# SBUF re-layout of the hybrid decoder: offset split-weight buffers for the weight-stationary groups, with small scan and constant tensors moved to make room

A Trainium2 kernel in raw Bass, reviewed for correctness before it was run.

## The reference

~~~python
import jax, jax.numpy as jnp
from jax import lax
import numpy as np
D_MODEL = 2048
BATCH = 1
SEQ = 256
DEPTH = 2
HEAD_DIM = 64
ATTN_WIDTH = D_MODEL // 2
N_Q_HEADS = ATTN_WIDTH // HEAD_DIM
N_KV_HEADS = N_Q_HEADS // 4
Q_PER_KV = N_Q_HEADS // N_KV_HEADS
KV_WIDTH = N_KV_HEADS * HEAD_DIM
WINDOW = 128
ATTN_BLOCK = 128
SSM_WIDTH = D_MODEL - ATTN_WIDTH
SSM_HEAD_DIM = 64
SSM_HEADS = SSM_WIDTH // SSM_HEAD_DIM
SSM_GROUPS = 4
HEADS_PER_GROUP = SSM_HEADS // SSM_GROUPS
D_STATE = 128
CONV_WIDTH = 4
CHUNK = 128
CONV_CH = SSM_WIDTH + 2 * SSM_GROUPS * D_STATE
MIX_WIDTH = ATTN_WIDTH + SSM_WIDTH
SPLIT_SIZES = (ATTN_WIDTH, KV_WIDTH, KV_WIDTH, SSM_WIDTH, CONV_CH, SSM_HEADS)
IN_PROJ_WIDTH = sum(SPLIT_SIZES)
SPLIT_POINTS = tuple(int(s) for s in np.cumsum(SPLIT_SIZES)[:-1])
D_FF = ((8 * D_MODEL // 3 + 255) // 256) * 256
EPS = 1e-6
DT_MIN = 0.001
DT_MAX = 0.1
kernel_name = 'hybrid_swa_sink_mamba2_parallel_heads'
def rms_norm(x, w):
    xf = x.astype(jnp.float32)
    y = xf * lax.rsqrt(jnp.mean(xf * xf, axis=-1, keepdims=True) + EPS)
    return (y * w.astype(jnp.float32)).astype(x.dtype)
def alibi_slopes():
    h = np.arange(1, N_Q_HEADS + 1, dtype=np.float32)
    return jnp.asarray(np.power(np.float32(2.0), -8.0 * h / N_Q_HEADS), jnp.float32)
def sliding_window_attention(q, k, v, q_norm_w, k_norm_w, sinks):
    b, L = q.shape[0], q.shape[1]
    nb = L // ATTN_BLOCK
    q = rms_norm(q, q_norm_w)
    k = rms_norm(k, k_norm_w)
    qb = q.reshape(b, nb, ATTN_BLOCK, N_KV_HEADS, Q_PER_KV, HEAD_DIM)
    def band(t):
        tb = t.reshape(b, nb, ATTN_BLOCK, N_KV_HEADS, HEAD_DIM)
        prev = jnp.pad(tb, ((0, 0), (1, 0), (0, 0), (0, 0), (0, 0)))[:, :-1]
        return jnp.concatenate([prev, tb], axis=2)
    kb, vb = band(k), band(v)
    scores = jnp.einsum('bnqhgd,bnkhd->bnhgqk', qb, kb,
                        preferred_element_type=jnp.float32) * (HEAD_DIM ** -0.5)
    r = jnp.arange(ATTN_BLOCK)[:, None]
    j = jnp.arange(2 * ATTN_BLOCK)[None, :]
    dist = ATTN_BLOCK + r - j
    key_pos = (jnp.arange(nb)[:, None, None] - 1) * ATTN_BLOCK + j[None]
    valid = (dist >= 0)[None] & (dist < WINDOW)[None] & (key_pos >= 0)
    slopes = alibi_slopes().reshape(N_KV_HEADS, Q_PER_KV)
    bias = -slopes[:, :, None, None] * dist.astype(jnp.float32)
    scores = jnp.where(valid[None, :, None, None], scores + bias, -jnp.inf)
    sink = sinks.astype(jnp.float32).reshape(N_KV_HEADS, Q_PER_KV)[None, None, :, :, None, None]
    m = jnp.maximum(jnp.max(scores, axis=-1, keepdims=True), sink)
    p = jnp.exp(scores - m)
    probs = p / (jnp.sum(p, axis=-1, keepdims=True) + jnp.exp(sink - m))
    out = jnp.einsum('bnhgqk,bnkhd->bnqhgd', probs.astype(vb.dtype), vb)
    return out.reshape(b, L, ATTN_WIDTH)
def causal_depthwise_conv(u, w, bias):
    out = lax.conv_general_dilated(u, w[:, None, :], window_strides=(1,),
                                   padding=[(CONV_WIDTH - 1, 0)],
                                   dimension_numbers=('NWC', 'WIO', 'NWC'),
                                   feature_group_count=u.shape[-1])
    return out + bias
def ssd_chunked(xs, dt, a, bm, cm):
    b, L = xs.shape[0], xs.shape[1]
    nc = L // CHUNK
    x = xs.reshape(b, nc, CHUNK, SSM_GROUPS, HEADS_PER_GROUP, SSM_HEAD_DIM)
    dtc = dt.reshape(b, nc, CHUNK, SSM_GROUPS, HEADS_PER_GROUP)
    bc = bm.reshape(b, nc, CHUNK, SSM_GROUPS, D_STATE)
    cc = cm.reshape(b, nc, CHUNK, SSM_GROUPS, D_STATE)
    cum = jnp.cumsum(dtc * a.reshape(SSM_GROUPS, HEADS_PER_GROUP), axis=2)
    xdt = x * dtc[..., None]
    cum_t = jnp.moveaxis(cum, 2, -1)
    seg = cum_t[..., :, None] - cum_t[..., None, :]
    causal = jnp.tril(jnp.ones((CHUNK, CHUNK), dtype=bool))
    decay = jnp.exp(jnp.where(causal, seg, -jnp.inf))
    cb = jnp.einsum('bclgn,bcsgn->bcgls', cc, bc)
    y_diag = jnp.einsum('bcgkls,bcsgkp->bclgkp', cb[:, :, :, None] * decay, xdt)
    decay_to_end = jnp.exp(cum[:, :, -1:] - cum)
    states = jnp.einsum('bclgn,bclgk,bclgkp->bcgkpn', bc, decay_to_end, xdt)
    chunk_decay = jnp.exp(cum[:, :, -1])
    def step(h, inp):
        s_c, d_c = inp
        return h * d_c[..., None, None] + s_c, h
    init = jnp.zeros((b, SSM_GROUPS, HEADS_PER_GROUP, SSM_HEAD_DIM, D_STATE), states.dtype)
    _, prev = lax.scan(step, init, (jnp.moveaxis(states, 1, 0), jnp.moveaxis(chunk_decay, 1, 0)))
    prev = jnp.moveaxis(prev, 0, 1)
    y_off = jnp.einsum('bclgn,bcgkpn,bclgk->bclgkp', cc, prev, jnp.exp(cum))
    return (y_diag + y_off).reshape(b, L, SSM_HEADS, SSM_HEAD_DIM)
def mamba2_mixer(z, xbc, dt_raw, conv_w, conv_b, dt_bias, a_log, d_skip, norm_w):
    b, L = z.shape[0], z.shape[1]
    xbc = jax.nn.silu(causal_depthwise_conv(xbc, conv_w, conv_b)).astype(jnp.float32)
    xs = xbc[..., :SSM_WIDTH].reshape(b, L, SSM_HEADS, SSM_HEAD_DIM)
    bm = xbc[..., SSM_WIDTH:SSM_WIDTH + SSM_GROUPS * D_STATE].reshape(b, L, SSM_GROUPS, D_STATE)
    cm = xbc[..., SSM_WIDTH + SSM_GROUPS * D_STATE:].reshape(b, L, SSM_GROUPS, D_STATE)
    dt = jax.nn.softplus(dt_raw.astype(jnp.float32) + dt_bias.astype(jnp.float32))
    a = -jnp.exp(a_log.astype(jnp.float32))
    y = ssd_chunked(xs, dt, a, bm, cm) + d_skip.astype(jnp.float32)[:, None] * xs
    g = (y.reshape(b, L, SSM_WIDTH) * jax.nn.silu(z.astype(jnp.float32)))
    g = g.reshape(b, L, SSM_GROUPS, SSM_WIDTH // SSM_GROUPS)
    g = g * lax.rsqrt(jnp.mean(g * g, axis=-1, keepdims=True) + EPS)
    g = g.reshape(b, L, SSM_WIDTH) * norm_w.astype(jnp.float32)
    return g.astype(z.dtype)
def setup_inputs(seed: int = 0) -> dict:
    key = jax.random.key(seed)
    ks = jax.random.split(key, 20)
    f32 = jnp.float32
    def nrm(k, shape, scale):
        return jax.random.normal(k, shape, f32) * scale
    log_dt = jax.random.uniform(ks[9], (DEPTH, SSM_HEADS), f32,
                                float(np.log(DT_MIN)), float(np.log(DT_MAX)))
    dt0 = jnp.exp(log_dt)
    dt_bias = dt0 + jnp.log(-jnp.expm1(-dt0))
    return {
        'x': nrm(ks[0], (BATCH, SEQ, D_MODEL), 1.0),
        'attn_norm_w': 1.0 + nrm(ks[1], (DEPTH, D_MODEL), 0.02),
        'w_in': nrm(ks[2], (DEPTH, D_MODEL, IN_PROJ_WIDTH), D_MODEL ** -0.5),
        'q_norm_w': 1.0 + nrm(ks[3], (DEPTH, HEAD_DIM), 0.02),
        'k_norm_w': 1.0 + nrm(ks[4], (DEPTH, HEAD_DIM), 0.02),
        'sinks': nrm(ks[5], (DEPTH, N_Q_HEADS), 0.5),
        'conv_w': nrm(ks[6], (DEPTH, CONV_WIDTH, CONV_CH), CONV_WIDTH ** -0.5),
        'conv_b': nrm(ks[7], (DEPTH, CONV_CH), 0.02),
        'dt_bias': dt_bias,
        'a_log': jnp.log(jax.random.uniform(ks[8], (DEPTH, SSM_HEADS), f32, 1.0, 16.0)),
        'd_skip': 1.0 + nrm(ks[10], (DEPTH, SSM_HEADS), 0.1),
        'ssm_norm_w': 1.0 + nrm(ks[11], (DEPTH, SSM_WIDTH), 0.02),
        'w_out': nrm(ks[12], (DEPTH, MIX_WIDTH, D_MODEL), MIX_WIDTH ** -0.5),
        'ffn_norm_w': 1.0 + nrm(ks[13], (DEPTH, D_MODEL), 0.02),
        'w_gate': nrm(ks[14], (DEPTH, D_MODEL, D_FF), D_MODEL ** -0.5),
        'w_up': nrm(ks[15], (DEPTH, D_MODEL, D_FF), D_MODEL ** -0.5),
        'w_down': nrm(ks[16], (DEPTH, D_FF, D_MODEL), D_FF ** -0.5),
    }
def reference(x, attn_norm_w, w_in, q_norm_w, k_norm_w, sinks, conv_w, conv_b, dt_bias,
              a_log, d_skip, ssm_norm_w, w_out, ffn_norm_w, w_gate, w_up, w_down):
    b, L = x.shape[0], x.shape[1]
    for l in range(DEPTH):
        h = rms_norm(x, attn_norm_w[l])
        proj = h @ w_in[l]
        q, k, v, z, xbc, dt_raw = jnp.split(proj, SPLIT_POINTS, axis=-1)
        attn = sliding_window_attention(
            q.reshape(b, L, N_Q_HEADS, HEAD_DIM),
            k.reshape(b, L, N_KV_HEADS, HEAD_DIM),
            v.reshape(b, L, N_KV_HEADS, HEAD_DIM),
            q_norm_w[l], k_norm_w[l], sinks[l])
        ssm = mamba2_mixer(z, xbc, dt_raw, conv_w[l], conv_b[l], dt_bias[l], a_log[l],
                           d_skip[l], ssm_norm_w[l])
        mixed = jnp.concatenate([attn.astype(x.dtype), ssm.astype(x.dtype)], axis=-1) @ w_out[l]
        x = (x + mixed).astype(x.dtype)
        h = rms_norm(x, ffn_norm_w[l])
        ff = (jax.nn.silu(h @ w_gate[l]) * (h @ w_up[l])) @ w_down[l]
        x = (x + ff).astype(x.dtype)
    return x
_drawn_inputs = setup_inputs
def setup_inputs(seed=0):
    import zlib
    import numpy as np
    out = dict(_drawn_inputs(seed))
    spreads = {}
    factors = {'q_norm_w': 8.0,
     'k_norm_w': 8.0,
     'sinks': 87.978,
     'ssm_norm_w': 3.326,
     'ffn_norm_w': 3.181}
    for name, (base, spread) in spreads.items():
        noise = np.random.default_rng([zlib.crc32(name.encode()), seed]).standard_normal(out[name].shape)
        drawn = base * np.exp(spread * noise) if base else spread * noise
        out[name] = __import__('jax').numpy.asarray(drawn.astype(out[name].dtype))
    for name, factor in factors.items():
        out[name] = (out[name] * factor).astype(out[name].dtype)
    return out
~~~

## The kernel before

This version passed the check below.

Parts that the change does not touch are left out, as marked.

~~~python
import math
from contextlib import ExitStack
import concourse.bass as bass
from concourse import mybir
ALU = mybir.AluOpType
ACT = mybir.ActivationFunctionType
F32 = mybir.dt.float32
F32R = mybir.dt.float32r
BF16 = mybir.dt.bfloat16
AX_X = mybir.AxisListType.X
P = 128
N = 512
HEAD = 64
Q_PER_KV = 4
CONV_W = 4
EPS = 1e-6
NEG = -1.0e30
RING = 4
WARM = 12
LEAD = 3
B_, C_ = 2, 3
def hybrid_decoder(nc, x, attn_norm_w, w_in, q_norm_w, k_norm_w, sinks, conv_w, conv_b, dt_bias, a_log,
                   d_skip, ssm_norm_w, w_out, ffn_norm_w, w_gate, w_up, w_down, out):
    DEPTH, D, _ = w_in.shape
    T = x.shape[1] // P
    TOK = T * P
    KT = D // P
    HQ = sinks.shape[1]
    HKV = HQ // Q_PER_KV
    HS = dt_bias.shape[1]
    GROUPS = 4
    HPG = HS // GROUPS
    GW = HPG * HEAD
    FF = w_gate.shape[2]
    FCH = FF // N
    DCH = D // N
    CT = N // P
    PPG = KT // 2
    assert T == 2 and KT == 16 and HQ == 16 and HS == 16 and FF == FCH * N and PPG % RING == 0
    KV_COL = HQ * HEAD
    Z_COL = KV_COL + 2 * HKV * HEAD
    XBC_COL = Z_COL + HS * HEAD
    DT_COL = XBC_COL + conv_b.shape[1]
    IN_COLS = [XBC_COL + N * j for j in range(4)] + [KV_COL, 0, N, Z_COL, Z_COL + N]
    G_IN = len(IN_COLS)
    OUT_ROWS = [0, 2, 4, 8, 10, 6, 12, 14]
    P_OUT = G_IN * PPG
    P_FF = P_OUT + DCH * PPG
    FT = FF // P
    PER_FF = 2 * PPG
    P_DOWN = P_FF + FCH * PER_FF
    DOWN = FT // 2
    PAIRS = P_DOWN + DCH * DOWN
    ALL = DEPTH * PAIRS
    GROUPS_ALL = G_IN + DCH + 2 * FCH + DCH
    def bank_of(layer, idx):
        return 2 * ((layer * GROUPS_ALL + idx) % 2)
    def in_bank(layer, g):
        return bank_of(layer, g)
    def out_bank(layer, n):
        return bank_of(layer, G_IN + n)
    def gate_bank(layer, c):
        return bank_of(layer, G_IN + DCH + 2 * c)
    def up_bank(layer, c):
        return bank_of(layer, G_IN + DCH + 2 * c + 1)
    def down_bank(layer, n):
        return bank_of(layer, G_IN + DCH + 2 * FCH + n)
    V_ATTN, V_FFN, V_SSM, V_CB, V_CW = 0, KT, 2 * KT, 2 * KT + 8, 2 * KT + 8 + 16
    V_Q = V_CW + CONV_W * 16
    V_K = V_Q + 1
    VROWS = V_K + 1
    SLOPES = [float(2.0 ** (-8.0 * (h + 1) / HQ)) for h in range(HQ)]
    ctx = ExitStack()
    with ctx:
        def sb(name, shape, dt=F32, align=32):
            return ctx.enter_context(nc.sbuf_tensor(name, shape, dt, align_bytes=align))
        def sem(name):
            return ctx.enter_context(nc.semaphore(name))
        ps = ctx.enter_context(nc.psum_tensor("ps", [P, 8, N], F32))
        raw = sb("raw", [P, RING, 2, N], F32, 512)
        w_hi = sb("w_hi", [P, RING, 2, N], F32R, 512)
        w_lo = sb("w_lo", [P, RING, 2, N], F32R, 512)
        xr = sb("xr", [P, T, D], F32, 512)
        ea = sb("ea", [P, HS])
        h_hi = sb("h_hi", [P, KT, TOK], F32R, 64)
        h_lo = sb("h_lo", [P, KT, TOK], F32R, 64)
        rsb = sb("rsb", [P, TOK])
        stage = sb("stage", [P, 2, T, N])
        ident = sb("ident", [P, P])
        identb = sb("identb", [P, P], BF16)
        tri = sb("tri", [P, P])
        ones = sb("ones", [P, P])
        maskb = sb("maskb", [P, HPG, P], BF16)
        dist = sb("dist", [P, 3 * P])
        MEANS = [D, HEAD, GW]
        numbers = sb("numbers", [P, 8])
        vrows = sb("vrows", [VROWS, P])
        vecs = sb("vecs", [P, VROWS])
        qw = sb("qw", [P, 1])
        dtb = sb("dtb", [P, HS])
        alog = sb("alog", [P, HS])
        dskip = sb("dskip", [P, HS])
        sink = sb("sink", [P, HQ])
        wdt = sb("wdt", [P, KT, HS])
        wdt_s = sb("wdt_s", [P, KT * 2 * HS + P - 2 * HS], F32R)
        wdt_parts = wdt_s[:, 0:KT * 2 * HS].rearrange("p (k a h) -> p k a h", a=2, h=HS)
        ssx = sb("ssx", [P, T, DCH])
        xsum = sb("xsum", [P, T])
        rsv = sb("rsv", [P, T])
        rs = sb("rs", [P, T])
        ssq = sb("ssq", [P, T, 8])
        rqv = sb("rqv", [P, T, 8])
        rq = sb("rq", [P, T, 8])
        ssg = sb("ssg", [P, 2, T, 2])
        rgv = sb("rgv", [P, T, 2])
        rg = sb("rg", [P, T, 2])
        dta_ = sb("dta", [P, T, HS])
        dt = sb("dt", [P, T, HS])
        cums = sb("cums", [P, 3, HS])
        ncum = sb("ncum", [P, T, HS])
        crest = sb("crest", [P, T, HS])
        PIECE = 32
        cpart = sb("cpart", [P, T, 4, PIECE], BF16)
        cumT = sb("cumT", [P, TOK], BF16)
        pick = sb("pick", [P, HS], BF16)
        togo = sb("togo", [P, HS])
        ecum = sb("ecum", [P, HS])
        dte = sb("dte", [P, HS])
        vaug = sb("vaug", [P, T, HKV, HEAD + 1])
        mx = sb("mx", [P, 4, 2, T])
        es = sb("es", [P, 2, 2, T])
        den = sb("den", [P, 2, 2, T])
        TILE = TOK * 4
        at_hi = (229344 - 2 * FT * TILE) // 1024 * 1024
        at_lo = at_hi + FT * TILE
        m_hi = f_hi = nc.alloc_sbuf_tensor_at("f_hi", [P, FT, TOK], F32R, offset=at_hi)
        m_lo = f_lo = nc.alloc_sbuf_tensor_at("f_lo", [P, FT, TOK], F32R, offset=at_lo)
        sp = nc.alloc_sbuf_tensor_at("sp", [P, 6, T, HS], F32, offset=at_lo + FT * TILE)
        dtx = nc.alloc_sbuf_tensor_at("dtx", [P, T, HS], F32, offset=at_lo + FT * TILE + 6 * T * HS * 4)
        free = {at_hi + KT * TILE: at_lo, at_lo + KT * TILE: at_lo + FT * TILE}
        def under(name, shape):
            size = 4 * math.prod(shape[1:])
            for at, end in free.items():
                if at + size <= end:
                    del free[at]
                    free[at + size] = end
                    return nc.alloc_sbuf_tensor_at(name, shape, F32, offset=at)
            raise ValueError(name)
        acc = under("acc", [P, CT, TOK])
        bt = under("bt", [P, GROUPS, TOK])
        ctm = under("ctm", [P, GROUPS, TOK])
        ys = under("ys", [P, T, HS * HEAD])
        kT = under("kT", [P, HKV, TOK])
        qT = under("qT", [P, HQ // 2, TOK])
        sc = under("sc", [P, 2, 2, 3 * P])
        decay = under("decay", [P, 2, HPG, P])
        pT = under("pT", [P, 2, 3 * P])
        btok = under("btok", [P, GROUPS, P])
        xdt = under("xdt", [P, 2, GW])
        dx = under("dx", [P, 2, GW])
        ao = under("ao", [P, 2, T, P])
        xde = under("xde", [P, GW])
        state = under("state", [P, GW])
        dtT = under("dtT", [P, TOK])
        raw_landed = [sem(f"raw_landed{i}") for i in range(RING)]
        hi_split = sem("hi_split")
        lo_split = sem("lo_split")
        pair_used = sem("pair_used")
        act_evac = sem("act_evac")
        mixed_added, down_added = sem("mixed_added"), sem("down_added")
        x_landed = [sem(f"x_landed{n}") for n in range(4)]
        rows_landed = sem("rows_landed")
        params_landed = sem("params_landed")
        set_up, ident_ready, const_ready = sem("set_up"), sem("ident_ready"), sem("const_ready")
        vec_psum, vec_ready = sem("vec_psum"), sem("vec_ready")
        xT_psum, h_hi_ready, h_lo_ready = sem("xT_psum"), sem("h_hi_ready"), sem("h_lo_ready")
        x_squares, x_sums, rs_ready = sem("x_squares"), sem("x_sums"), sem("rs_ready")
        wdt_hi_ready, wdt_lo_ready, dt_psum = sem("wdt_hi_ready"), sem("wdt_lo_ready"), sem("dt_psum")
        dtT_ready, dt_turned = sem("dtT_ready"), sem("dt_turned")
        cpart_ready, cumT_psum, cumT_ready = sem("cpart_ready"), sem("cumT_psum"), sem("cumT_ready")
# ... lines 181 to 205 left out
        def load_x(eng, n):
            cols = slice(n * N, (n + 1) * N)
            eng.dma_start(xr[:, :, cols], x[0, :, cols].rearrange("(t p) d -> p t d", p=P)).then_inc(x_landed[n], 16)
        block = ctx.enter_context(nc.Block())
        @block.sync
        def _(sp):
            load_x(sp, 0)
            def load_pair(slot, pair, source):
                sp.wait_ge(lo_split, pair + 1)
                sp.dma_start(raw[:, slot, :, :], source.rearrange("o (k p) n -> p (o k) n", p=P)) \
                    .then_inc(raw_landed[slot], 16)
            def load_rows(layer):
                one = slice(layer, layer + 1)
# ... lines 219 to 225 left out
                for at, src in ((V_Q, q_norm_w), (V_K, k_norm_w)):
                    sp.dma_start(vrows[at:at + 1, :].rearrange("o (w d) -> o w d", w=2),
                                 src[one, :].unsqueeze(1).broadcast_to([1, 2, HEAD])).then_inc(rows_landed, 16)
            def store(n):
                sp.wait_ge(down_added, (DEPTH - 1) * DCH + n + 1)
                sp.dma_start(out[0, :, n * N:(n + 1) * N].rearrange("(t p) d -> p t d", p=P),
                             xr[:, :, n * N:(n + 1) * N]).then_inc(stored, 16)
            def source(layer, p):
                one = slice(layer, layer + 1)
                if p < P_OUT:
                    w, r, col = w_in, 2 * (p % PPG), IN_COLS[p // PPG]
                elif p < P_FF:
                    w, r, col = w_out, OUT_ROWS[p % PPG], (p - P_OUT) // PPG * N
                elif p < P_DOWN:
                    c, q = (p - P_FF) // PER_FF, (p - P_FF) % PER_FF
                    w, r, col = (w_gate, w_up)[q // PPG], 2 * (q % PPG), c * N
                else:
                    n, q = (p - P_DOWN) // DOWN, (p - P_DOWN) % DOWN
                    w, r, col = w_down, 2 * q, n * N
                return w[one, r * P:(r + 2) * P, col:col + N]
            for layer in range(DEPTH):
                for p in range(PAIRS):
                    load_pair(p % RING, layer * PAIRS + p, source(layer, p))
                    if layer == 0 and p == 1:
                        load_rows(0)
# ... lines 251 to 255 left out
            sp.wait_ge(stored, DCH * 16)
        @block.gpsimd
        def _(pool):
            own = Steps(pool, pool_step)
            def once(ins, n=[0]):
                n[0] += 1
                ins.then_inc(set_up, 1)
                pool.wait_ge(set_up, n[0])
            for s, credit in ((lo_split, RING), (pair_used, RING)):
                pool.memset(numbers[:, 5:6], 0.0).then_inc(s, credit)
                once(pool.memset(numbers[:, 6:7], 0.0))
            once(pool.memset(ident[:, :], 0.0))
            once(pool.affine_select(out=ident[:, :], in_=ident[:, :], compare_op=ALU.not_equal, fill=1.0, base=0,
                                    pattern=[[-1, P]], channel_multiplier=1))
            pool.memset(numbers[:, 7:8], 0.0).then_inc(ident_ready, 1)
            once(pool.memset(ones[:, :], 1.0))
            once(pool.affine_select(out=tri[:, :], in_=ones[:, :], compare_op=ALU.is_ge, fill=0.0, base=0,
                                    pattern=[[1, P]], channel_multiplier=-1))
            once(pool.tensor_copy(identb[:, :], ident[:, :]))
            load_x(pool, 1)
            once(pool.memset(maskb[:, :, :], 0.0))
            once(pool.affine_select(out=maskb[:, :, :], in_=maskb[:, :, :], compare_op=ALU.is_ge, fill=NEG, base=0,
                                    pattern=[[0, HPG], [1, P]], channel_multiplier=-1))
            once(pool.iota(dist[:, 0:P], pattern=[[1, P]], base=0, channel_multiplier=-1,
                           allow_small_or_imprecise_dtypes=True))
            once(pool.iota(dist[:, P:3 * P], pattern=[[1, 2 * P]], base=-P, channel_multiplier=-1,
                           allow_small_or_imprecise_dtypes=True))
            once(pool.affine_select(out=dist[:, 0:P], in_=dist[:, 0:P], compare_op=ALU.is_ge, fill=NEG, base=0,
                                    pattern=[[-1, P]], channel_multiplier=1))
            once(pool.affine_select(out=dist[:, P:3 * P], in_=dist[:, P:3 * P], compare_op=ALU.is_ge, fill=NEG,
                                    base=P, pattern=[[-1, 2 * P]], channel_multiplier=1))
            once(pool.affine_select(out=dist[:, P:3 * P], in_=dist[:, P:3 * P], compare_op=ALU.is_gt, fill=NEG,
                                    base=0, pattern=[[1, 2 * P]], channel_multiplier=-1))
            for i, value in enumerate([1.0 / n for n in MEANS] + [EPS, -0.5]):
                once(pool.memset(numbers[:, i:i + 1], value))
            once(pool.memset(vaug[:, :, :, HEAD:HEAD + 1], 1.0))
            load_x(pool, 2)
            once(pool.memset(cpart[:, :, :, :], 0.0))
            once(pool.tensor_tensor(crest[:, 0, :], ident[:, 0:HS], ident[:, PIECE:PIECE + HS], ALU.add))
            once(pool.tensor_tensor(pick[:, :], crest[:, 0, :], ident[:, 2 * PIECE:2 * PIECE + HS], ALU.add))
            once(pool.memset(wdt_s[:, KT * 2 * HS:].bitcast(F32), 0.0))
            load_x(pool, 3)
            pool.memset(numbers[:, 7:8], 0.0).then_inc(const_ready, 1)
            for layer in range(DEPTH):
# ... lines 300 to 304 left out
                def power(out_, v, total, n, done):
                    def const(i):
                        c = numbers[:, i:i + 1]
                        return c.broadcast_to([P, v.shape[1]]) if len(v.shape) == 2 else \
                            c.unsqueeze(2).broadcast_to([P, v.shape[1], v.shape[2]])
                    own.done(pool.tensor_tensor(v, total, const(MEANS.index(n)), ALU.mult))
                    own.done(pool.tensor_tensor(v, v, const(3), ALU.add))
# ... lines 312 to 330 left out
                def scan_inputs(u):
# ... lines 332 to 345 left out
                    x_in = heads(ys[:, c, cols])
                    pool.tensor_tensor(heads(xdt[:, b, :]), x_in, spread(dt[:, c, hs]), ALU.mult).then_inc(xdt_ready, 1)
                    if c == 0:
                        pool.tensor_tensor(heads(xde[:, :]), x_in, spread(dte[:, hs]), ALU.mult).then_inc(xdt_ready, 1)
# ... lines 350 to 374 left out
                power(rs[:, :], rsv[:, :], xsum[:, :], D, lambda i: i.then_inc(rs_ready, 1))
        @block.tensor
        def _(pe):
            def products(slot, pair, rows, bank, lhs_hi, lhs_lo, first, last):
                pe.wait_ge(lo_split, pair + (1 + RING))
                for k in range(2):
                    for lhs, w in ((lhs_hi, w_hi), (lhs_lo, w_hi), (lhs_hi, w_lo)):
                        for t in range(T):
                            done = nc.tensor.matmul(ps[:, bank + t, :], lhs[:, rows + k, t * P:(t + 1) * P],
                                                    w[:, slot, k, :],
                                                    start=(first and k == 0 and w is w_hi and lhs is lhs_hi),
                                                    stop=(last and k == 1 and w is w_lo))
                done.then_inc(pair_used, 1)
            def turned(bank, tiles, s, parts=1):
                for i, (at, src) in enumerate(tiles):
                    done = nc.tensor.transpose(ps[0:src.shape[1], bank + at // N, at % N:at % N + src.shape[0]],
                                               src, ident[0:src.shape[0], 0:src.shape[0]])
                    if (i + 1) % (len(tiles) // parts) == 0:
                        done.then_inc(s, 1)
            def chunk_tiles(v, n=CT):
                return [(m * TOK + t * P, v(t)[:, m * P:(m + 1) * P]) for m in range(n) for t in range(T)]
            def turn_x(layer, norm, n):
                if norm == 1:
                    pe.wait_ge(mixed_added, layer * DCH + (n + 1))
                elif layer == 0:
                    pe.wait_ge(x_landed[n], 16)
                else:
                    pe.wait_ge(down_added, (layer - 1) * DCH + (n + 1))
                if n >= 2:
                    pe.wait_ge(h_lo_ready, layer * 16 + (norm * 8 + 2 * (n - 1)))
                turned(4 + 2 * (n % 2), chunk_tiles(lambda t: xr[:, t, n * N:(n + 1) * N]), xT_psum, 2)
            def products_turned(slot, pair, rows, bank, first, last):
                pe.wait_ge(lo_split, pair + (1 + RING))
                for k in range(2):
                    for m in range(CT):
                        for h, w in ((h_hi, w_hi), (h_lo, w_hi), (h_hi, w_lo)):
                            done = nc.tensor.matmul(ps[:, bank + m // 2, m % 2 * TOK:(m % 2 + 1) * TOK],
                                                    w[:, slot, k, m * P:(m + 1) * P], h[:, rows + k, :],
                                                    start=(first and k == 0 and w is w_hi and h is h_hi and m % 2 == 0),
                                                    stop=(last and k == 1 and w is w_lo), skip_group_check=True)
                done.then_inc(pair_used, 1)
            def spread_rs(layer):
                pe.wait_ge(rs_ready, layer * 2 + 1)
                for t in range(T):
                    last = nc.tensor.transpose(ps[:, 7, t * P:(t + 1) * P], rs[:, t:t + 1].broadcast_to([P, P]),
                                               ident[:, :])
                last.then_inc(rsb_psum, 1)
            def conv_out(layer, j):
                pe.wait_ge(silu_ready, layer * 4 + (j + 1))
                if j == B_:
                    tiles = [(g * P, bt[:, g, 0:P]) for g in range(GROUPS)]
                else:
                    tiles = [(t * N + m * P, acc[:, m, t * P:(t + 1) * P]) for t in range(T) for m in range(CT)]
                turned(4, tiles, tok_psum)
            def dt_products(layer):
                pe.wait_ge(wdt_lo_ready, layer + 1)
                for k in range(KT):
                    for h in (h_hi, h_lo):
                        done = nc.tensor.matmul(ps[:, 6, 0:TOK], wdt_s[:, k * 2 * HS:k * 2 * HS + P], h[:, k, :],
                                                start=(k == 0 and h is h_hi), stop=(k == KT - 1 and h is h_lo))
                done.then_inc(dt_psum, 1)
            def turn_dt(layer):
                pe.wait_ge(dtT_ready, layer + 1)
                pe.wait_ge(rsb_ready, layer + 1)
                turned(7, [(t * P, dtT[:, t * P:(t + 1) * P]) for t in range(T)], dt_turned)
            def cumulate(layer):
                pe.wait_ge(const_ready, 1)
                pe.wait_ge(dta_ready, layer * 2 + 2)
                for t in range(T):
                    nc.tensor.matmul(ps[:, 6, t * HS:(t + 1) * HS], tri[:, :], dta_[:, t, :], start=True, stop=True)
                nc.tensor.matmul(ps[:, 6, 2 * HS:3 * HS], ones[:, :], dta_[:, 0, :], start=True, stop=True) \
                    .then_inc(cum_psum, 1)
            def turn_cum(layer):
                pe.wait_ge(cpart_ready, layer + 1)
                for t in range(T):
                    last = nc.tensor.matmul(ps[:, 7, t * P:(t + 1) * P],
                                            cpart[:, t, :, :].rearrange("p a h -> p (a h)"), identb[:, :],
                                            start=True, stop=True)
                last.then_inc(cumT_psum, 1)
            def scan_a(layer, u):
                g, c = u // 2, u % 2
                if u == 0:
                    pe.wait_ge(silu_ready, layer * 4 + 4)
                    pe.wait_ge(cum_ready, layer + 1)
                    pe.wait_ge(cumT_ready, layer + 1)
                else:
                    pe.wait_ge(y_ready, layer * 8 + u)
                    pe.wait_ge(state_ready, layer * 4 + (u + 1) // 2)
                nc.tensor.matmul(ps[:, 6, :], identb[:, :], maskb[:, :, :].rearrange("p h l -> p (h l)"),
                                 start=True, stop=False, skip_group_check=True)
                for k in range(HPG):
                    h = g * HPG + k
                    nc.tensor.matmul(ps[:, 6, k * P:(k + 1) * P], pick[:, h:h + 1].broadcast_to([P, P]),
                                     cumT[:, c * P:(c + 1) * P], start=False, stop=(k == HPG - 1), skip_group_check=True)
                cols = slice(c * P, (c + 1) * P)
                nc.tensor.matmul(ps[:, 7, 0:P], bt[:, g, cols], ctm[:, g, cols], start=True, stop=True) \
                    .then_inc(seg_psum, 1)
            def scan_b(layer, u):
# ... lines 473 to 475 left out
                for k in range(HPG):
                    nc.tensor.matmul(ps[:, 7, 2 * P + k * HEAD:2 * P + (k + 1) * HEAD], decay[:, u % 2, k, :],
                                     xdt[:, u % 2, k * HEAD:(k + 1) * HEAD], start=True, stop=True)
                if c == 0:
                    if g == 0:
                        pe.wait_ge(tok_ready, layer * 3 + 3)
                    last = nc.tensor.matmul(ps[:, 6, 0:GW], btok[:, g, :], xde[:, :], start=True, stop=True)
                else:
                    pe.wait_ge(state_ready, layer * 4 + (g + 1))
                    last = nc.tensor.matmul(ps[:, 6, 0:GW], ctm[:, g, P:2 * P], state[:, :], start=True, stop=True)
                last.then_inc(y_psum, 1)
            def turn_qk(layer, k):
# ... lines 488 to 557 left out
            for layer in range(DEPTH):
# ... lines 559 to 636 left out
                for c in range(FCH):
# ... lines 638 to 641 left out
                    for q in range(PPG):
                        if c == 0:
                            pe.wait_ge(h_lo_ready, layer * 16 + (8 + q + 1))
                        products(q % RING, base + (P_FF + c * PER_FF + q), 2 * q, gate_bank(layer, c), h_hi, h_lo,
                                 q == 0, q == PPG - 1)
                        if c and q == 2:
                            turn_ff(layer, c - 1)
# ... lines 649 to 652 left out
                    else:
                        pe.wait_ge(ff_ready, layer * FCH + c)
                    for q in range(PPG):
                        products(q % RING, base + (P_FF + c * PER_FF + PPG + q), 2 * q, up_bank(layer, c), h_hi, h_lo,
                                 q == 0, q == PPG - 1)
                for n in range(DCH):
                    if n == 0:
# ... lines 660 to 664 left out
                    for q in range(DOWN):
                        if n == 0 and q % 2 == 0:
                            pe.wait_ge(ff_lo, layer * 2 * FCH + 2 * (q // 2 + 1))
                        products(q % RING if n % 2 == 0 else (q + 2) % RING, base + (P_DOWN + n * DOWN + q), 2 * q,
                                 down_bank(layer, n), f_hi, f_lo, q == 0, q == DOWN - 1)
                        if n == 0 and q == 2:
                            turn_ff(layer, FCH - 1)
                        if layer + 1 < DEPTH and n == 0 and q == 0:
                            turn_vecs(layer + 1)
                        if layer + 1 < DEPTH and n and q == 1:
                            if n == 2:
                                pe.wait_ge(vec_ready, layer + 2)
                            turn_x(layer + 1, 0, n - 1)
        @block.scalar
        def _(act):
            own = Steps(act, act_step)
            def split(pair):
                slot = pair % RING
                act.wait_ge(raw_landed[slot], 16 * (pair // RING + 1))
                act.wait_ge(pair_used, pair + 1)
                nc.scalar.copy(w_hi[:, slot, :, :], raw[:, slot, :, :]).then_inc(hi_split, 1)
            def turned_hi(dst, row, bank, vec, turned_, first, s):
                for b in range(2):
                    act.wait_ge(turned_, first + b)
                    for k in range(2):
                        m = 2 * b + k
                        last = nc.scalar.activation(dst[:, row + m, :], ps[:, bank + b, k * TOK:(k + 1) * TOK],
                                                    ACT.Copy, scale=vecs[:, vec + m:vec + m + 1])
                    last.then_inc(s, 1)
            def x_hi(layer, norm, n):
                turned_hi(h_hi, CT * n, 4 + 2 * (n % 2), (V_ATTN, V_FFN)[norm] + CT * n, xT_psum,
                          layer * 16 + (norm * 8 + 2 * n + 1), h_hi_ready)
            def squares(layer, out_, src, total, last=False):
                ins = nc.scalar.activation(out_, src, ACT.Square, accum_out=total)
                if last:
                    ins.then_inc(x_squares, 1)
                else:
                    own.done(ins)
            def x_square(layer, i):
                t, half = i // 2, i % 2
                for n in (2 * half, 2 * half + 1):
                    act.wait_ge(x_landed[n], 16)
                squares(layer, stage[:, 0].rearrange("p t n -> p (t n)"), xr[:, t, half * 2 * N:(half + 1) * 2 * N],
                        ssx[:, t, half:half + 1], i == 3)
            def x_chunk_squares(layer, norm, n):
# ... lines 710 to 713 left out
                for t in range(T):
                    squares(layer, stage[:, 0, t, :], xr[:, t, n * N:(n + 1) * N], ssx[:, t, n:n + 1],
                            n == DCH - 1 and t == T - 1)
            def evacuate(layer, g):
                act.wait_ge(pair_used, layer * PAIRS + ((g + 1) * PPG + RING))
                if 4 <= g < 6:
                    act.wait_ge(conv_ready, layer * 4 + (g - 1))
# ... lines 721 to 737 left out
            def rsb_out(layer):
                act.wait_ge(rsb_psum, layer + 1)
                nc.scalar.copy(rsb[:, :], ps[:, 7, 0:TOK]).then_inc(rsb_ready, 1)
            def silu(layer, j):
                act.wait_ge(conv_ready, layer * 4 + (j + 1))
# ... lines 743 to 774 left out
            def p_out(layer, a):
                act.wait_ge(pT_psum, layer * 8 + (a + 1))
                nc.scalar.copy(pT[:, 0, :], ps[:, 4, 0:3 * P]).then_inc(pT_act, 1)
            def ao_hi(layer, a):
                act.wait_ge(aoT_psum, layer * 8 + (a + 1))
                nc.scalar.copy(m_hi[:, a, :], ps[:, 7, 0:TOK]).then_inc(ma_hi, 1)
            def gate_squares(layer, z):
                act.wait_ge(gated, layer * 2 + (z + 1))
# ... lines 783 to 790 left out
            def silu_gate(layer, c):
                act.wait_ge(pair_used, layer * PAIRS + (P_FF + c * PER_FF + PPG + RING))
                if c:
                    act.wait_ge(ff_ready, layer * FCH + c)
# ... lines 795 to 815 left out
            for layer in range(DEPTH):
                base = layer * PAIRS
                for p in range(PAIRS):
# ... lines 819 to 827 left out
                    if p == 6:
                        act.wait_ge(params_landed, layer * 80 + 80)
                        nc.scalar.copy(wdt_parts[:, :, 0, :], wdt[:, :, :]).then_inc(wdt_hi_ready, 1)
                    if p == 8:
                        rsb_out(layer)
# ... lines 833 to 838 left out
                    if p == 20:
                        act.wait_ge(cumT_psum, layer + 1)
                        nc.scalar.copy(cumT[:, :], ps[:, 7, 0:TOK]).then_inc(cumT_ready, 1)
                    if p == 19:
                        act.wait_ge(cum_ready, layer + 1)
# ... lines 844 to 851 left out
                    if 40 <= p < 56:
# ... lines 853 to 855 left out
                        elif u % 2 == 0:
                            act.wait_ge(y_psum, layer * 8 + (u + 1))
                            nc.scalar.copy(state[:, :], ps[:, 6, 0:GW]).then_inc(state_ready, 1)
                    if 57 <= p < 73 and p % 2:
                        exps(layer, (p - 57) // 2)
# ... lines 861 to 876 left out
                    if P_FF <= p < P_DOWN:
                        c, q = (p - P_FF) // PER_FF, (p - P_FF) % PER_FF
                        if q == PPG - 1:
                            silu_gate(layer, c)
                        if c and q == 3:
# ... lines 882 to 884 left out
                    if layer + 1 < DEPTH and p == P_DOWN + 1:
                        act.wait_ge(vec_psum, layer + 2)
                        own.done(nc.scalar.copy(vecs[:, :], ps[:, 6, 0:VROWS]))
                        nc.scalar.mul(qw[:, :], vecs[:, V_Q:V_Q + 1], HEAD ** -0.5).then_inc(vec_ready, 1)
                    if layer + 1 < DEPTH and p > P_DOWN + DOWN:
                        n, q = (p - P_DOWN) // DOWN - 1, (p - P_DOWN) % DOWN
                        if q == 1:
                            x_hi(layer + 1, 0, n)
                        if q == 2:
                            x_chunk_squares(layer + 1, 0, n)
        @block.vector
        def _(dve):
            own = Steps(dve, dve_step)
            v_ = nc.vector
            def split_lo(pair):
                slot = pair % RING
                dve.wait_ge(hi_split, pair + 1)
                v_.tensor_tensor(w_lo[:, slot, :, :], raw[:, slot, :, :], w_hi[:, slot, :, :].bitcast(F32),
                                 ALU.subtract).then_inc(lo_split, 1)
            def turned_lo(dst, hi, row, bank, vec, hi_ready, first, s):
                for b in range(2):
                    dve.wait_ge(hi_ready, first + b)
                    for k in range(2):
                        m = 2 * b + k
                        last = v_.scalar_tensor_tensor(dst[:, row + m, :], ps[:, bank + b, k * TOK:(k + 1) * TOK],
                                                       vecs[:, vec + m:vec + m + 1], hi[:, row + m, :].bitcast(F32),
                                                       ALU.mult, ALU.subtract)
                    last.then_inc(s, 1)
            def x_lo(layer, norm, n):
                turned_lo(h_lo, h_hi, CT * n, 4 + 2 * (n % 2), (V_ATTN, V_FFN)[norm] + CT * n, h_hi_ready,
                          layer * 16 + (norm * 8 + 2 * n + 1), h_lo_ready)
            def x_sum(layer, norm, n):
                dve.wait_ge(x_squares, layer * 2 + (norm + 1))
# ... lines 918 to 922 left out
            def dt_out(layer):
                dve.wait_ge(const_ready, 1)
                dve.wait_ge(dt_psum, layer + 1)
                v_.tensor_copy(dtT[:, :], ps[:, 6, 0:TOK]).then_inc(dtT_ready, 1)
            def dt_in(layer):
                dve.wait_ge(dt_turned, layer + 1)
# ... lines 929 to 968 left out
            def channels(layer, j):
                if j == 0:
                    dve.wait_ge(rsb_ready, layer + 1)
                dve.wait_ge(pair_used, layer * PAIRS + ((j + 1) * PPG + RING))
                at = in_bank(layer, j)
                v_.tensor_tensor(by_tile(stage[:, j % 2]), by_tile(ps[:, at:at + 2, :]),
                                 rsb[:, :].unsqueeze(1).broadcast_to([P, CT, TOK]), ALU.mult).then_inc(ch_ready, 1)
            def conv(layer, j, m):
                if m == 0:
# ... lines 978 to 1055 left out
            def add_mixed(layer, n):
                dve.wait_ge(pair_used, layer * PAIRS + (P_OUT + (n + 1) * PPG + RING))
                for t in range(T):
                    v = xr[:, t, n * N:(n + 1) * N]
                    last = v_.tensor_tensor(v, v, ps[:, out_bank(layer, n) + t, :], ALU.add)
                last.then_inc(mixed_added, 1)
            def add_down(layer, n):
                dve.wait_ge(pair_used, layer * PAIRS + (P_DOWN + (n + 1) * DOWN + RING))
                for t in range(T):
                    v = xr[:, t, n * N:(n + 1) * N]
# ... lines 1066 to 1068 left out
            def form_ff(layer, c):
                dve.wait_ge(pair_used, layer * PAIRS + (P_FF + (c + 1) * PER_FF + RING))
                dve.wait_ge(gate_silu, layer * FCH + c + 1)
                if c:
# ... lines 1073 to 1151 left out
_INS = ['x', 'attn_norm_w', 'w_in', 'q_norm_w', 'k_norm_w', 'sinks', 'conv_w', 'conv_b', 'dt_bias', 'a_log',
        'd_skip', 'ssm_norm_w', 'w_out', 'ffn_norm_w', 'w_gate', 'w_up', 'w_down']
def kernel(**inputs):
# ... lines 1155 to 1160 left out
    for name in _INS:
        a = _np.ascontiguousarray(inputs[name])
        arrays[f"in_{name}_dram"] = a
        args.append(nc.dram_tensor(f"in_{name}_dram", a.shape, _mybir.dt.from_np(a.dtype), kind="ExternalInput").ap())
    shape = inputs['x'].shape
    args.append(nc.dram_tensor("out_0_dram", shape, _mybir.dt.float32, kind="ExternalOutput").ap())
# ... lines 1167 to 1170 left out
~~~

## The change

The split weight buffers get 32 spare columns per ring slot. Pairs used as the stationary operand (the four convolution groups) are written 16 elements further in than pairs that stream, and the activation buffers move to 128-byte alignment. To pay for the extra space, `dta`, `dt` and `ncum` go into the alignment gap in front of `raw`, and the `ones` matrix is replaced by a broadcast of the last column of `tri`. `cumT` is laid over the tail of the feed-forward area, which is idle during the mixer. The arithmetic is meant to stay the same.

~~~diff
--- before.py
+++ after.py
@@ -52,8 +52,10 @@
     DOWN = FT // 2
     PAIRS = P_DOWN + DCH * DOWN
     ALL = DEPTH * PAIRS
     GROUPS_ALL = G_IN + DCH + 2 * FCH + DCH
+    def weights_stationary(p):
+        return p < 4 * PPG
     def bank_of(layer, idx):
         return 2 * ((layer * GROUPS_ALL + idx) % 2)
     def in_bank(layer, g):
         return bank_of(layer, g)
@@ -76,21 +78,29 @@
             return ctx.enter_context(nc.sbuf_tensor(name, shape, dt, align_bytes=align))
         def sem(name):
             return ctx.enter_context(nc.semaphore(name))
         ps = ctx.enter_context(nc.psum_tensor("ps", [P, 8, N], F32))
+        dta_ = nc.alloc_sbuf_tensor_at("dta", [P, T, HS], F32, offset=16512)
+        dt = nc.alloc_sbuf_tensor_at("dt", [P, T, HS], F32, offset=16512 + 128)
+        ncum = nc.alloc_sbuf_tensor_at("ncum", [P, T, HS], F32, offset=16512 + 256)
         raw = sb("raw", [P, RING, 2, N], F32, 512)
-        w_hi = sb("w_hi", [P, RING, 2, N], F32R, 512)
-        w_lo = sb("w_lo", [P, RING, 2, N], F32R, 512)
-        xr = sb("xr", [P, T, D], F32, 512)
+        w_hi_all = sb("w_hi", [P, RING, 2 * N + 32], F32R, 128)
+        w_lo_all = sb("w_lo", [P, RING, 2 * N + 32], F32R, 128)
+        def shifted(buffer, by):
+            return buffer[:, :, by:by + 2 * N].rearrange("p s (k n) -> p s k n", k=2)
+        w_hi, w_lo = shifted(w_hi_all, 0), shifted(w_lo_all, 0)
+        w_hi_s, w_lo_s = shifted(w_hi_all, 16), shifted(w_lo_all, 16)
+        def split_buffers(p):
+            return (w_hi_s, w_lo_s) if weights_stationary(p) else (w_hi, w_lo)
+        xr = sb("xr", [P, T, D], F32, 128)
+        h_hi = sb("h_hi", [P, KT, TOK], F32R, 128)
+        h_lo = sb("h_lo", [P, KT, TOK], F32R, 128)
+        rsb = sb("rsb", [P, TOK])
         ea = sb("ea", [P, HS])
-        h_hi = sb("h_hi", [P, KT, TOK], F32R, 64)
-        h_lo = sb("h_lo", [P, KT, TOK], F32R, 64)
-        rsb = sb("rsb", [P, TOK])
         stage = sb("stage", [P, 2, T, N])
         ident = sb("ident", [P, P])
         identb = sb("identb", [P, P], BF16)
         tri = sb("tri", [P, P])
-        ones = sb("ones", [P, P])
         maskb = sb("maskb", [P, HPG, P], BF16)
         dist = sb("dist", [P, 3 * P])
         MEANS = [D, HEAD, GW]
         numbers = sb("numbers", [P, 8])
@@ -113,16 +123,12 @@
         rq = sb("rq", [P, T, 8])
         ssg = sb("ssg", [P, 2, T, 2])
         rgv = sb("rgv", [P, T, 2])
         rg = sb("rg", [P, T, 2])
-        dta_ = sb("dta", [P, T, HS])
-        dt = sb("dt", [P, T, HS])
         cums = sb("cums", [P, 3, HS])
-        ncum = sb("ncum", [P, T, HS])
         crest = sb("crest", [P, T, HS])
         PIECE = 32
         cpart = sb("cpart", [P, T, 4, PIECE], BF16)
-        cumT = sb("cumT", [P, TOK], BF16)
         pick = sb("pick", [P, HS], BF16)
         togo = sb("togo", [P, HS])
         ecum = sb("ecum", [P, HS])
         dte = sb("dte", [P, HS])
@@ -161,8 +167,9 @@
         ao = under("ao", [P, 2, T, P])
         xde = under("xde", [P, GW])
         state = under("state", [P, GW])
         dtT = under("dtT", [P, TOK])
+        cumT = nc.alloc_sbuf_tensor_at("cumT", [P, TOK], BF16, offset=at_lo + FT * TILE - TOK * 4)
         raw_landed = [sem(f"raw_landed{i}") for i in range(RING)]
         hi_split = sem("hi_split")
         lo_split = sem("lo_split")
         pair_used = sem("pair_used")
@@ -267,10 +274,10 @@
             once(pool.memset(ident[:, :], 0.0))
             once(pool.affine_select(out=ident[:, :], in_=ident[:, :], compare_op=ALU.not_equal, fill=1.0, base=0,
                                     pattern=[[-1, P]], channel_multiplier=1))
             pool.memset(numbers[:, 7:8], 0.0).then_inc(ident_ready, 1)
-            once(pool.memset(ones[:, :], 1.0))
-            once(pool.affine_select(out=tri[:, :], in_=ones[:, :], compare_op=ALU.is_ge, fill=0.0, base=0,
+            once(pool.memset(tri[:, :], 1.0))
+            once(pool.affine_select(out=tri[:, :], in_=tri[:, :], compare_op=ALU.is_ge, fill=0.0, base=0,
                                     pattern=[[1, P]], channel_multiplier=-1))
             once(pool.tensor_copy(identb[:, :], ident[:, :]))
             load_x(pool, 1)
             once(pool.memset(maskb[:, :, :], 0.0))
@@ -406,13 +413,13 @@
             def products_turned(slot, pair, rows, bank, first, last):
                 pe.wait_ge(lo_split, pair + (1 + RING))
                 for k in range(2):
                     for m in range(CT):
-                        for h, w in ((h_hi, w_hi), (h_lo, w_hi), (h_hi, w_lo)):
+                        for h, w in ((h_hi, w_hi_s), (h_lo, w_hi_s), (h_hi, w_lo_s)):
                             done = nc.tensor.matmul(ps[:, bank + m // 2, m % 2 * TOK:(m % 2 + 1) * TOK],
                                                     w[:, slot, k, m * P:(m + 1) * P], h[:, rows + k, :],
-                                                    start=(first and k == 0 and w is w_hi and h is h_hi and m % 2 == 0),
-                                                    stop=(last and k == 1 and w is w_lo), skip_group_check=True)
+                                                    start=(first and k == 0 and w is w_hi_s and h is h_hi and m % 2 == 0),
+                                                    stop=(last and k == 1 and w is w_lo_s), skip_group_check=True)
                 done.then_inc(pair_used, 1)
             def spread_rs(layer):
                 pe.wait_ge(rs_ready, layer * 2 + 1)
                 for t in range(T):
@@ -441,9 +448,9 @@
                 pe.wait_ge(const_ready, 1)
                 pe.wait_ge(dta_ready, layer * 2 + 2)
                 for t in range(T):
                     nc.tensor.matmul(ps[:, 6, t * HS:(t + 1) * HS], tri[:, :], dta_[:, t, :], start=True, stop=True)
-                nc.tensor.matmul(ps[:, 6, 2 * HS:3 * HS], ones[:, :], dta_[:, 0, :], start=True, stop=True) \
+                nc.tensor.matmul(ps[:, 6, 2 * HS:3 * HS], tri[:, P - 1:P].broadcast_to([P, P]), dta_[:, 0, :], start=True, stop=True) \
                     .then_inc(cum_psum, 1)
             def turn_cum(layer):
                 pe.wait_ge(cpart_ready, layer + 1)
                 for t in range(T):
@@ -681,9 +688,9 @@
             def split(pair):
                 slot = pair % RING
                 act.wait_ge(raw_landed[slot], 16 * (pair // RING + 1))
                 act.wait_ge(pair_used, pair + 1)
-                nc.scalar.copy(w_hi[:, slot, :, :], raw[:, slot, :, :]).then_inc(hi_split, 1)
+                nc.scalar.copy(split_buffers(pair % PAIRS)[0][:, slot, :, :], raw[:, slot, :, :]).then_inc(hi_split, 1)
             def turned_hi(dst, row, bank, vec, turned_, first, s):
                 for b in range(2):
                     act.wait_ge(turned_, first + b)
                     for k in range(2):
@@ -898,9 +905,10 @@
             v_ = nc.vector
             def split_lo(pair):
                 slot = pair % RING
                 dve.wait_ge(hi_split, pair + 1)
-                v_.tensor_tensor(w_lo[:, slot, :, :], raw[:, slot, :, :], w_hi[:, slot, :, :].bitcast(F32),
+                hi, lo = split_buffers(pair % PAIRS)
+                v_.tensor_tensor(lo[:, slot, :, :], raw[:, slot, :, :], hi[:, slot, :, :].bitcast(F32),
                                  ALU.subtract).then_inc(lo_split, 1)
             def turned_lo(dst, hi, row, bank, vec, hi_ready, first, s):
                 for b in range(2):
                     dve.wait_ge(hi_ready, first + b)
~~~

## The check

The check is the build for the chip, then a run in the instruction-level simulator with its race detector on. The run must end, and the outputs must be finite and agree with the reference within bounds. The ways it can end:

A. it passes
B. a data race: two accesses to the same memory (SBUF, PSUM or DRAM) that nothing orders, a PSUM bank conflict among them
C. a semaphore race: a wait that different increments can meet, or an increment or clear that is not ordered with a wait and can change what the wait sees
D. deadlock or hang: instructions wait on each other for ever, whether the build finds the cycle, the simulator stops, or the run times out
E. NaN or inf turns up in an output or on the way
F. wrong values: finite, but they differ from the reference by more than the check allows
G. a read of memory that was never written or still holds another tile's data, or an access out of bounds
H. the build refuses the kernel: no space, an operand or instruction that the hardware rules do not allow, or a check of the builder such as low-precision accumulation
I. the chip stops the program with an error

## The review, before the run

**`cumT` at its new address (least trusted).** The offset is `at_lo + FT * TILE - TOK * 4`.
- FT = 44 and TILE = 1024, so `at_hi` = 138240, `at_lo` = 183296 and the end of `f_lo` is 228352. `cumT` takes bytes 227328 to 227840.
- `under()` fills the same area. It deletes the key it used and inserts the new one at the end of the dict, so allocations alternate between region A (154624–183296) and region B (199680–228352).
- Region A receives acc, ctm, kT, sc, pT and xdt. Region B receives bt 199680, ys 203776, qT 211968, decay 220160, btok 224256 and dx 226304–228352.
- Region B is then full. ao, xde, state and dtT go to A, and dtT ends at 183296.
- The sizes sum to 57344, exactly both regions, so no byte is spare.

The top 1024 bytes of B are therefore `dx[:, 1, :]`. They are not `dtT`, which the `TOK * 4` suggests and which would be dead by then. `cumT` lies on `dx[:, 1, 0:128]`.

**Are the two live together?**
- ACT writes `cumT` at `p == 20`. PE reads it in every `scan_a`, u = 0..7, through `cumT[:, c * P:(c + 1) * P]`.
- `dx` is the two-slot D·x buffer of the same scan. Its write is in lines left out, presumably in Pool's `scan_inputs` beside `xdt[:, b, :]`, with slot 1 for odd u.
- `scan_a(0)` waits only on `silu_ready`, `cum_ready` and `cumT_ready`.
- `scan_a(1)` waits on `y_ready` and `state_ready` for unit 0. Neither follows or precedes Pool's `dx` write for u = 1.
- A first use of slot 1 had no reason to wait for PE's reads of `cumT`, because the two were disjoint before. The same holds for u = 3 against `scan_a(2)` and `scan_a(3)`.
- By the Trainium skill's page "Trainium Architecture — The Big Picture", only semaphores order the engines. This is a Pool write against PE reads with no order.
- Where the order does exist, as in `scan_a(2)` after `y_ready`, PE reads fp32 halves as bf16. On a chip that gives wrong decays and possibly NaN, but only after the first unordered pair.

**Shifted weight buffers.** Slot stride is 1056 elements, and the views cover 0–1024 and 16–1040, so slots never overlap. Reuse of a slot in the other view is ordered by `act.wait_ge(pair_used, pair + 1)` with credit RING. `split` and `split_lo` choose by `pair % PAIRS < 32`, matching the four groups that `channels` consumes in turned form. The `is` tests compare the same view objects, so start and stop flags are unchanged. Safe.

**Space.** Assuming `raw` at 16896, the old stack ended near 138208, under 138240. The change adds 1024 and removes 1408, giving about 137824. It fits.

**`dta`, `dt`, `ncum`.** Three tensors of 128 bytes fill 16512–16896, ending at 33·512 where a 512-aligned `raw` starts. This rests on the allocator's base being at or below 16512. The exact fit makes that credible.

**`tri` for `ones`.** `tri[p, l]` is 1 for l ≥ p, so column 127 is all ones and the chunk total is unchanged. The broadcast stationary form is already used for `pick`. The in-place `affine_select` follows the `ident` pattern, with `once` waits. Safe unless a hidden line still names `ones`.

**Old contents of the feed-forward tail.** In layer 1, `cumT` is written after `cumT_psum`, which follows layer 0's down products in PE order. Safe.

**Semaphores and PSUM.** No increment, wait or bank changed.

Chances: A 6%, B 74%, C 1%, D 1%, E 8%, F 7%, G 1%, H 2%, I 0%.

Forecast: B

## The result

The version failed with a data race.

~~~text
RaceCondition: Single-core race (core 0)
READ(cumT_72) without proper synchronization with prior op WRITE(dx_67) which is Pool instruction #50, but this READ is only synchronized with Pool instructions through #44.
Prior Instruction I-1659 :  PL TensorTensor out=[dt.float32@dx_67_set+256:[[512, 128], [1, 256]]] in=[dt.float32@ys_59_set+1024:[[2048, 128], [1, 256]], dt.float32@dskip_set:[[16, 128], [1, 4], [0, 64]]] op=AluOpType.mult  update:S[xdt_ready]++1
Current Instruction I-2901 :  PE Matmult out=[dt.float32@ps_set+3072:[[4096, 128], [1, 128]]] in=[dt.bfloat16@cumT_72_set:[[256, 128], [1, 128]], dt.bfloat16@pick_set:[[16, 128], [0, 128]]] start_tensor_calc=False stop_tensor_calc=False tile_size=(128, 128) tile_position=(0, 0) 
~~~

## The repair

A later version passed the same check. Against the failing version:

~~~diff
--- before.py
+++ after.py
@@ -138,22 +138,24 @@
         den = sb("den", [P, 2, 2, T])
         TILE = TOK * 4
         at_hi = (229344 - 2 * FT * TILE) // 1024 * 1024
         at_lo = at_hi + FT * TILE
         m_hi = f_hi = nc.alloc_sbuf_tensor_at("f_hi", [P, FT, TOK], F32R, offset=at_hi)
         m_lo = f_lo = nc.alloc_sbuf_tensor_at("f_lo", [P, FT, TOK], F32R, offset=at_lo)
         sp = nc.alloc_sbuf_tensor_at("sp", [P, 6, T, HS], F32, offset=at_lo + FT * TILE)
         dtx = nc.alloc_sbuf_tensor_at("dtx", [P, T, HS], F32, offset=at_lo + FT * TILE + 6 * T * HS * 4)
         free = {at_hi + KT * TILE: at_lo, at_lo + KT * TILE: at_lo + FT * TILE}
+        placed = {}
         def under(name, shape):
             size = 4 * math.prod(shape[1:])
             for at, end in free.items():
                 if at + size <= end:
+                    placed[name] = at
                     del free[at]
                     free[at + size] = end
                     return nc.alloc_sbuf_tensor_at(name, shape, F32, offset=at)
             raise ValueError(name)
         acc = under("acc", [P, CT, TOK])
         bt = under("bt", [P, GROUPS, TOK])
         ctm = under("ctm", [P, GROUPS, TOK])
         ys = under("ys", [P, T, HS * HEAD])
         kT = under("kT", [P, HKV, TOK])
@@ -162,19 +164,19 @@
         decay = under("decay", [P, 2, HPG, P])
         pT = under("pT", [P, 2, 3 * P])
         btok = under("btok", [P, GROUPS, P])
         xdt = under("xdt", [P, 2, GW])
         dx = under("dx", [P, 2, GW])
         ao = under("ao", [P, 2, T, P])
         xde = under("xde", [P, GW])
         state = under("state", [P, GW])
         dtT = under("dtT", [P, TOK])
-        cumT = nc.alloc_sbuf_tensor_at("cumT", [P, TOK], BF16, offset=at_lo + FT * TILE - TOK * 4)
+        cumT = nc.alloc_sbuf_tensor_at("cumT", [P, TOK], BF16, offset=placed["dtT"])
         raw_landed = [sem(f"raw_landed{i}") for i in range(RING)]
         hi_split = sem("hi_split")
         lo_split = sem("lo_split")
         pair_used = sem("pair_used")
         act_evac = sem("act_evac")
         mixed_added, down_added = sem("mixed_added"), sem("down_added")
         x_landed = [sem(f"x_landed{n}") for n in range(4)]
         rows_landed = sem("rows_landed")
         params_landed = sem("params_landed")
~~~

## Which parts matter

Each of these was run through the same check:

- only the part of the repair at lines 147 to 147 (from `def under(name, shape):`) of the failing version: failed with a data race, as before
- the repair without its part at lines 171 to 171 (from `cumT = nc.alloc_sbuf_tensor_at("cumT", [P, TOK], BF16, offset=at_lo + `) of the failing version: failed with a data race, as before

## Why

**The fault.** The new line places `cumT` by a guess about the allocator:

`cumT = nc.alloc_sbuf_tensor_at("cumT", [P, TOK], BF16, offset=at_lo + FT * TILE - TOK * 4)`

Here `FT` is 44 and `TILE` is 1024, so `at_lo` is 183296 and the offset is 227328. `TOK * 4` is the size of `dtT`, the last tensor given out by `under()`, but `dtT` does not end there.

`under()` deletes the key it used and appends the new one, so the two regions take turns. The upper region receives bt, ys, qT, decay, btok and dx. Their sizes of 4096, 8192, 8192, 4096, 2048 and 2048 bytes add up to 28672, which fills 199680 to 228352. The last four tensors go to the lower region, where `dtT` occupies 182272 to 183296.

The top 1024 bytes of the upper region are therefore `dx[:, 1, :]`. `cumT` takes 512 bytes, so all of it lies on `dx[:, 1, 0:128]`.

**The message.** The operands identify both sides:
- The write goes to `dx_67_set+256`, which is slot 1. Its source `ys_59_set+1024` is c = 1, and `dskip_set` at offset 0 is group 0, so this is unit u = 1.
- The read takes `cumT` and `pick` at offset 0 and writes `ps_set+3072`, bank 6. That is c = 0, h = 0, so it is the k = 0 matmul over `cumT` in `scan_a` for u = 0.

In the simulated run Pool had already prepared unit 1 when PE issued unit 0's reads. The Pool write announces itself through `xdt_ready`. For u = 0, `scan_a` waits only on `silu_ready`, `cum_ready` and `cumT_ready`. The waits cover Pool only through #44, while the write is #50.

A wait alone would not cure this. PE reads `cumT` in every unit from 0 to 7, while slot 1 of `dx` is refilled along the way. The two are live together and cannot share bytes.

**The repair.** The line that removes the fault is `offset=placed["dtT"]`, which moves `cumT` to 182272. `dtT` is dead by then: PE turns it in `turn_dt`, `dt_in` waits on `dt_turned`, and the step sizes that come from it feed `cumulate` and then `turn_cum`. ACT writes `cumT` only after `cumT_psum`, which `turn_cum` increments. Some links of that chain are in lines left out, but the passing run supports it. This is a cure, because the conflicting bytes are no longer shared.

`placed = {}` and `placed[name] = at` only record addresses. The runs decide this: the part at line 147, `placed = {}`, failed alone with the race as before, and the repair without the `cumT` line, which keeps both recording lines, also failed as before. The `cumT` line needs the recording in order to name the address. A literal 182272 should do the same (not run).

The rest of the original change stayed in the passing version: the shifted weight buffers, the broadcast column of `tri`, and the three tensors in front of `raw`. None of it has to do with this failure.

**Not settled.** The message does not name the layer. It also does not show how wrong the output would have been, since the run stopped at the race.

## On a chip

Yes: PE would read fp32 bytes of `dx` as bf16 cumulative sums, which gives wrong decays and possibly NaN, and the overlap would corrupt later units even if the first pair happened to fall in a lucky order. This rests on the code's addresses and on the Trainium skill's page "Trainium Architecture — The Big Picture", which says that engines run independently and that unsynchronised access to the same memory is a real hazard; no chip run is shown.

## The review in hindsight

The review was right. The deciding step was to replay `under()` and follow the alternation of its dict, which showed that the top of the upper region is `dx[:, 1, :]` and not `dtT`. It then compared lifetimes: `cumT` is read in all eight units, and `dx` belongs to the same scan. The Pool write it could only presume, in lines left out, is the one in the message.

One place could be sharper. The review lists the waits of `scan_a(0)` and of `scan_a(1)`, and its word "Neither" leaves open whether the u = 1 write is argued against both. The reported pair is that write against `scan_a(0)`. Two slots let Pool prepare unit 1 before PE starts unit 0, and the printed waits of `scan_a` for u = 0 include no `xdt_ready`. The same argument covers both pairs, so the forecast did not suffer.

## What to carry to other kernels

When a tensor is placed by an absolute offset over another allocator's area, replay that allocator with real sizes to find which tensor holds those bytes; the last one allocated need not be at the top of the area. Then compare the lifetimes of the two tensors on every engine, because semaphores written while they were disjoint need not order them once they overlap. Taking the offset from the recorded address of the intended tensor, as this repair does, removes the guess about the address; the lifetimes still have to be compared.
